# A change to a kernel

A Trainium2 kernel in raw Bass. Each change is traced through the code before it is run; then its result is given, and at the end why.

## The inputs

From the reference program:

~~~python
D_MODEL = 1024
BATCH = 1
SEQ = 512
DEPTH = 1
CHUNK = 64
POOL_WIDTH = D_MODEL // 2
POOL_GROUPS = 4
POOL_GROUP_DIM = POOL_WIDTH // POOL_GROUPS
POOL_WINDOWS = (2, 4, 8, 16)
CONV_WIDTH = D_MODEL // 2
CONV_K = 31
D_FF = 4 * D_MODEL
IN_COLS = POOL_WIDTH + 2 * CONV_WIDTH + 2 * D_MODEL
EPS = 1e-6
NSA_HEADS = 8
NSA_KV_GROUPS = 2
NSA_HPG = NSA_HEADS // NSA_KV_GROUPS
NSA_HEAD_DIM = 64
N_NSA_BRANCH = 3
CMP_LEN = 32
CMP_STRIDE = 16
CMP_HIDDEN = 128
SLC_LEN = 64
SLC_TOPK = 16
WINDOW = 512
Q_BLOCK = 128
FORCE_SCORE = 1.0e4
GLA_HEADS = 4
GLA_DK = 64
GLA_DV = 128
GLA_GATE_RANK = 16
GLA_GATE_TAU = 16.0
GLA_CHUNK = 64
ROPE_THETA = 500000.0
ROPE_DIM = NSA_HEAD_DIM // 4
D_FF_2 = (8 * D_MODEL + 3 * 256 - 1) // (3 * 256) * 256
NEG_INF = -1e30
NSA_Q_COLS = NSA_HEADS * NSA_HEAD_DIM
NSA_KV_COLS = N_NSA_BRANCH * 2 * NSA_KV_GROUPS * NSA_HEAD_DIM
NSA_GATE_COLS = NSA_HEADS * N_NSA_BRANCH
GLA_QK_COLS = GLA_HEADS * GLA_DK
GLA_V_COLS = GLA_HEADS * GLA_DV
def setup_inputs(seed=0):
    out = dict(first_inputs(seed))
    for name, value in second_inputs(seed + 1).items():
        if name != "x":
            out[name + "_2"] = value
    return out
def setup_inputs(seed=0):
    import zlib
    import numpy as np
    out = dict(_drawn_inputs(seed))
    spreads = {}
    factors = {'conv_b': 2.851,
     'conv_ln_b': 5.95,
     'norm_mix_2': 6.48,
     'cmp_pe_k_2': 8.0,
     'cmp_pe_v_2': 38.038,
     'cmp_k_w1_2': 3.97,
     'cmp_k_w2_2': 4.038,
     'gla_gate_b_2': 5.708,
     'gla_norm_2': 8.0,
     'norm_ffn_2': 17.057}
    for name, (base, spread) in spreads.items():
        noise = np.random.default_rng([zlib.crc32(name.encode()), seed]).standard_normal(out[name].shape)
        drawn = base * np.exp(spread * noise) if base else spread * noise
        out[name] = jnp.asarray(drawn.astype(out[name].dtype))
    for name, factor in factors.items():
        out[name] = (out[name] * factor).astype(out[name].dtype)
    return out
~~~

## The kernel

This version passes the check below. Parts that the changes do not touch are left out, as marked.

~~~python
import numpy as np
import concourse.bass as bass
from concourse import mybir
from contextlib import ExitStack
P = 128
T = 512
D = 1024
KT = D // P
TT = T // P
POOL_G = 4
CONV_K = 31
CONV_C = 512
CC = CONV_C // P
EPS = 1e-6
SLAB = 256
HEADS, HD = 8, 64
N_CMP = 31
GLA_H, GLA_DK, GLA_DV = 4, 64, 128
# ... lines 19 to 78 left out
def build(nc, a, out):
    f32, f32r, bf16 = mybir.dt.float32, mybir.dt.float32r, mybir.dt.bfloat16
    ALU, ACT, AX = mybir.AluOpType, mybir.ActivationFunctionType, mybir.AxisListType
    ADD, SUB, MUL, MAX = ALU.add, ALU.subtract, ALU.mult, ALU.max
    def at(name, shape, dt, kb):
        return nc.alloc_sbuf_tensor_at(name, [P] + shape, dt, offset=16512 + int(kb * KB))
    def f(ap):
        return ap.bitcast(f32)
    XT = at("x_T", [KT, T], f32, 0)
    HHI, HLO = at("h_hi", [KT, T], f32r, 16), at("h_lo", [KT, T], f32r, 32)
    RING = 2
    RAW = [at(f"w_raw{i}", [KT, SLAB], f32, 48 + 8 * i) for i in range(RING)]
    WHI = [at(f"w_hi{i}", [KT, SLAB], f32r, 64 + 8 * i) for i in range(RING)]
    WLO = [at(f"w_lo{i}", [KT, SLAB], f32r, 80 + 8 * i) for i in range(RING)]
    CB = 96
# ... lines 94 to 97 left out
    EPSB = at("eps", [1], f32, CB + 3.25)
    SEL = at("group_32nd", [TT], f32, CB + 3.25 + 1 / 32)
    TMP16 = at("pool_head", [16], f32, CB + 3.375)
# ... lines 101 to 106 left out
    SB = 105
    SQ = [at(f"sq{i}", [T], f32, SB + 2 * i) for i in range(2)]
    HS = [at(f"h_now{i}", [T], f32, SB + 4 + 2 * i) for i in range(2)]
    SQA, RS, RSTD = (at(n, [T], f32, SB + 8 + 2 * j) for j, n in enumerate(("sq_sum", "root", "rstd")))
    ROOTR, RSTDR = at("root_rows", [P], f32, SB + 10), at("rstd_rows", [P], f32, SB + 10.5)
    R1 = 119.5
# ... lines 113 to 120 left out
    UPRAW = [at(f"up_raw{i}", [KT, SLAB], f32, R1 + 32 + 16 * i) for i in range(2)]
    UPLO = [at(f"up_lo{i}", [KT, SLAB], f32r, R1 + 32 + 16 * i) for i in range(2)]
    UPHI = [at(f"up_hi{i}", [KT, SLAB], f32r, R1 + 40 + 16 * i) for i in range(2)]
    CHI, CLO = at("conv_hi", [CC, T], f32r, R1 + 64.5), at("conv_lo", [CC, T], f32r, R1 + 72.5)
    PLD = at("pooled", [POOL_G, T], f32, R1 + 64.5)
    UP = [at(f"u_padded{i}", [16 + T], f32, R1 + (72.5, 84.5)[i]) for i in range(2)]
    S2 = [at(f"window_sum{i}", [16 + T], f32, R1 + 74.75 + 2.25 * i) for i in range(2)]
    POOLW = at("pool_w_sb", [POOL_G, P], f32, R1 + 82)
    SG = [at(f"glu_tanh{i}", [T], f32, SB + 4 + 2 * i) for i in range(2)]
    Y = at("y_T", [KT, T], f32, R1 + 66)
    HN = at("h_T", [KT, T], f32, R1 + 66)
# ... lines 132 to 137 stand in the diff
    ctx = ExitStack()
    sems = {}
    def S(name):
        if name not in sems:
            sems[name] = ctx.enter_context(nc.semaphore(name))
        return sems[name]
    raw_ready = [S(f"raw_ready{i}") for i in range(RING)]
    evac = [S(f"evacuated{i}") for i in range(4)]
    PH, s_at, b_at = {}, 0, 0
# ... lines 147 to 151 left out
        PH[name] = (s_at, n, b_at, bps)
        s_at, b_at = s_at + n, b_at + n * bps
    N_SLABS = s_at
    BLOCKS_BEFORE = []
    for s0, n, b0, bps in PH.values():
        BLOCKS_BEFORE += [b0 + j * bps for j in range(n)]
    BLOCKS_BEFORE.append(b_at)
    PIECES = [4 if PH["nsa"][0] + 3 <= s < PH["nsa"][0] + 5 else 2 for s in range(N_SLABS)]
# ... lines 160 to 177 stand in the diff
        return t[:, 0:6, :] if s >= PH["fdown2"][0] else t[:]
    def col(name, j=0, h=False):
        return PV[:, ROW0[name] + j:ROW0[name] + j + 1]
# ... lines 181 to 189 left out
    W1 = [at(f"cmp_w1_{i}", [16, P], f32, R1 + 8 * i) for i in range(2)]
# ... lines 191 to 193 left out
    QG, KG = at("q_gla", [2, T], f32, R1 + 32), at("k_gla", [2, T], f32, R1 + 36)
    VG = at("v_gla", [TT, GLA_H, GLA_DV], f32, R1 + 40)
    CUM, SMALL = at("log_decay", [2, T], f32, R1 + 48), at("lr_and_gates", [T], f32, R1 + 52)
# ... lines 197 to 205 left out
    QR, QT = at("q_raw", [4, T], f32, R1 + 66), at("q_rope", [4, T], f32, R1 + 32)
    KR, VT = at("k_rope", [2, T], f32, R1 + 74), at("v_tokens", [2, TT, P], f32, R1 + 78)
    RAWC = at("kv_cmp_raw", [2, T], f32, R1 + 82)
    COS, SIN = at("cos", [T], f32, SB + 8), at("sin", [T], f32, R1 + 86)
    OBHI, OBLO = at("ob_hi", [4, T], f32r, R1 + 40), at("ob_lo", [4, T], f32r, R1 + 48)
# ... lines 211 to 228 left out
    OAHI, OALO = at("oa_hi", [4, T], f32r, R1 + 66), at("oa_lo", [4, T], f32r, R1 + 32)
# ... lines 230 to 232 left out
    ROOT_TOK, RSTD_TOK = at("out_root", [TT], f32, SB + 12), at("out_rstd", [TT], f32, SB + 12.5)
    OUT_BANKS = M[0:3] + [G[(PH["fdown2"][2] + k) % 4] for k in (7, 4, 5, 6)] + M[0:1]
# ... lines 235 to 238 left out
    def _(sp):
        for t in range(TT):
            sp.dma_start(XTOK[:, t, :], a["x"][0, t * P:(t + 1) * P, :]).then_inc(S(f"x_loaded{t}"), 16)
# ... lines 242 to 255 stand in the diff
                    (raw[:, h:kts, :], w[:, k0 + h:k0 + kts, c0:c0 + SLAB])]
        def run(name, w, k0=0, c0=0, kts=KT):
            s0, n = PH[name][0:2]
# ... lines 259 to 265 stand in the diff
            load(4 + j, halves(4 + j, w_in, 0, SLAB * j))
        for j in range(8):
            load(6 + j, halves(6 + j, w_in, 0, 1536 + SLAB * j))
# ... lines 269 to 275 stand in the diff
            if ch:
                run(f"down{ch - 1}", w_down, k0=KT * (ch - 1))
# ... lines 278 to 291 stand in the diff
        run("merge_b", w_2, c0=C2_MG + D)
        run("merge_a", w_2, c0=C2_MG)
# ... lines 294 to 300 stand in the diff
        w_g, w_u, w_d = (tiles(a[n][0]) for n in ("w_ffn_gate_2", "w_ffn_up_2", "w_ffn_down_2"))
        def gate_up(name, c0):
            s0, n = PH[name][0:2]
            for i in range(n // 2):
                for j, w in enumerate((w_g, w_u)):
                    load(s0 + j + 2 * i, halves(s0 + j + 2 * i, w, 0, c0 + SLAB * i))
# ... lines 307 to 312 left out
        for k in range(KT):
            if k in DVE_TILES:
                sp.wait_ge(S("out_ready"), DVE_TILES.index(k) + 1)
# ... lines 316 to 321 left out
    def _(pe):
        squares = Count(S("sq_used"))
        def gemm(s, m, kts, col0, hi, lo, ready=None):
            pe.wait_ge(evac[m % 4], m // 4 + 1)
            bank, first = G[m % 4], True
            for n, kt in enumerate(kts):
                if ready:
                    ready(n)
                for w, x in ((hi_of, hi), (hi_of, lo), (lo_of, hi)):
                    last = n == len(kts) - 1 and w is lo_of
                    mm = nc.tensor.matmul(bank[:], w(s)[:, kt, col0:col0 + P], x(n), start=first, stop=last)
                    first = False
            mm.then_inc(S("block_full"), 1)
        def slab(s, hi, lo, kts=range(KT), ready=None):
            pe.wait_ge(S("lo_done"), s + 1)
            for b in range(2):
                gemm(s, BLOCKS_BEFORE[s] + b, kts, P * b, hi, lo, ready if b == 0 else None)
        def h(t):
            return lambda n: t[:, n, :]
# ... lines 341 to 360 stand in the diff
            s0, n, _, _ = PH[name]
            n = slabs or n
            for s in range(s0 + lo_slab, s0 + lo_slab + n):
                if new_h and s == s0 + lo_slab:
                    first_slab(s, 2, *new_h)
                else:
                    slab(s, hi, lo, kts, ready)
        def mean_rows(src, start, stop):
            for j in range(TT):
                mm = nc.tensor.matmul(M[0][32 * j:32 * j + 32, 0:P], INV[1024][:, 0:32], src[:, j * P:(j + 1) * P], start=start, stop=stop)
            return mm
        def spread_rstd(bank, n):
            pe.wait_ge(S("rows_inverted"), n)
            for j in range(TT):
                mm = nc.tensor.matmul(bank[:, j * P:(j + 1) * P], SEL[:, j:j + 1].broadcast_to([P, P]), RSTDR[:], start=True, stop=True)
            mm.then_inc(S("rstd_spread"), 1)
        def mean_of_tiles(width, count, bank, ready_sem, base, done_sem, src=None):
            for k in range(count):
                if ready_sem:
                    pe.wait_ge(ready_sem, base + k + 1)
                x = src[:, k, :] if src is not None else SQ[k % 2][:]
                mm = nc.tensor.matmul(bank[:], INV[width][:], x, start=k == 0, stop=k == count - 1)
                if k < count - 1:
                    squares.inc(mm)
            mm.then_inc(done_sem, 1)
        def mean_of_sum(n, last):
            pe.wait_ge(S("sq_added"), KT * (n + 1))
            nc.tensor.matmul(M[0][:], INV[1024][:], SQA[:], start=True, stop=False)
            pe.wait_ge(*last)
            nc.tensor.matmul(M[0][:], INV[1024][:], SQ[1][:], start=False, stop=True).then_inc(S("mean_ready"), 1)
# ... lines 391 to 404 left out
        nc.tensor.matmul(M[0][:], INV[D][:], DIAG[:].rearrange("p t n -> p (t n)"), start=True, stop=True).then_inc(S("mean_ready"), 1)
# ... lines 406 to 411 left out
        run("in", h(HHI), h(HLO), lo_slab=12, slabs=2)
        def half_depth(name, j, hi, lo):
            s0, _, b0, _ = PH[name]
            pe.wait_ge(S("lo_done"), s0 + j + 1)
            for b in range(4):
# ... lines 417 to 424 stand in the diff
        pe.wait_ge(S("conv_done"), CC)
        mean_of_tiles(512, CC, M[0], None, 0, S("ln_mean"), src=CV)
        half_depth("pool_out", 0, PHI, PLO)
        mean_of_tiles(512, CC, M[1], S("lsq_ready"), 0, S("ln_var"), src=PLD)
        half_depth("pool_out", 1, PHI, PLO)
        pe.wait_ge(S("clo_ready"), CC)
        for j in range(2):
            half_depth("conv_out", j, CHI, CLO)
        hlo = KT
        run("wo", h(HHI), h(HLO), ready=h_ready(hlo))
        pe.wait_ge(S("sq_added"), KT)
        mean_rows(SQA[:], True, False)
        pe.wait_ge(S("wo_squared"), KT)
        mean_rows(SQ[1][:], False, True).then_inc(S("mean_ready"), 1)
        spread_rstd(M[1], 1)
        hlo += KT
        def first_up():
# ... lines 442 to 454 left out
            mm.then_inc(S("mean_ready"), 1)
            for b in range(4):
                if b == 1:
                    spread_rstd(M[2], 2)
                for k in range(KT):
                    pe.wait_ge(S("hlo_ready"), hlo + k + 1)
                    mm = nc.tensor.matmul(G[(m + b) % 4][:], hi_of(s + b // 2)[:, k, P * (b % 2):P * (b % 2) + P], HLO[:, k, :],
                                          start=False, stop=k == KT - 1)
                mm.then_inc(S("block_full"), 1)
        first_up()
        run("up0", h(HHI), h(HLO), lo_slab=2, slabs=2)
        for ch in range(4):
            if ch:
                run(f"up{ch}", h(HHI), h(HLO))
            if ch:
# ... lines 470 to 477 stand in the diff
                misc[b].wait(pe)
            misc[b].n += 1
            return M[b]
        hlo = H2
        s0, _, m0, _ = PH["small"]
# ... lines 483 to 490 stand in the diff
            mm = nc.tensor.transpose(b1[:, t * 64:t * 64 + 64], SMALL[0:64, t * P:(t + 1) * P], IDENT[0:64, 0:64])
# ... lines 492 to 499 stand in the diff
            mm.then_inc(S(sem), 1)
        def v_head(hd):
            pe.wait_ge(*evac_at(BLOCKS_BEFORE[s0 + 3] + hd))
            to_tokens(VS[hd % 2], take(hd), "v_T")
        plain(4)
        v_head(0)
        v_head(1)
        plain(5)
# ... lines 508 to 642 left out
        sM, _, mM, _ = PH["merge_a"]
        def gate_matmuls(i, first, count):
            for x in range(first, first + count):
                bl, kt, n = x // 24, x % 24 // 3, x % 3
                m, s = mM + bl + 4 * i, sM + bl // 2 + 2 * i
                if x % 48 == 0:
# ... lines 649 to 656 stand in the diff
        def scores(step, g):
            t, q = step // 4, step % 4
            bank, w = take(g), t * P
            qs = QT[64 * g:64 * g + 64, q, w:w + P]
# ... lines 661 to 705 left out
        s0, _, b0, _ = PH["branch2"]
        for k in range(4):
            misc[k].wait(pe)
        for j in range(4):
            pe.wait_ge(S("lo_done"), s0 + j + 1)
            for b in range(4):
                hi, lo = ((OAHI, OALO), (OBHI, OBLO))[b % 2]
# ... lines 713 to 744 left out
    def _(act):
        for dst, src in [(IDENT[:], a["c_ident"]), (ROWS_T[0:N_ROWS, :], a["rows"]),
                         (CROWS_T[0:CONV_K * CC, :], a["conv_w"][0].rearrange("k (c p) -> (k c) p", p=P))]:
            act.dma_start(dst, src).then_inc(S("rows_loaded"), 16)
        for dst, src in [(RECIP[:], a["c_recip"].rearrange("p (g n) -> p g n", n=16)),
# ... lines 750 to 752 left out
            act.dma_start(dst, src).then_inc(S("consts_loaded"), 16)
        act.dma_start(POOLW[:], a["pool_w"][0].rearrange("g c d -> c g d")).then_inc(S("pool_w_loaded"), 16)
        root = Count(S("root_ready"))
# ... lines 756 to 763 stand in the diff
        def squares(used, x_base):
            for k in range(KT):
                act.wait_ge(S("x_ready"), x_base + k + 1)
                if k >= 2:
                    act.wait_ge(S("sq_used"), used + k - 1)
                nc.scalar.activation(SQ[k % 2][:], XT[:, k, :], ACT.Square).then_inc(S("sq_ready"), 1)
        def take_root(bank, sem, value):
            act.wait_ge(sem, value)
            root.inc(nc.scalar.activation(RS[:], bank[:], ACT.Sqrt, bias=EPSB[:]))
        def h_hi(base):
            for k in range(KT):
                act.wait_ge(S("hs_ready"), base + k + 1)
                nc.scalar.activation(HHI[:, k, :], HN[:, k, :], ACT.Copy).then_inc(S("hhi_ready"), 1)
        def run(name, evacuate, lo_slab=0, slabs=None):
            s0, n, b0, bps = PH[name]
            n = slabs or n
# ... lines 780 to 787 stand in the diff
        for t in range(TT):
            act.wait_ge(S(f"x_loaded{t}"), 16)
            if t:
                act.wait_ge(S("x_squared"), t)
            nc.scalar.activation(XSQ[:], XTOK[:, t, :], ACT.Square, accum_out=SUM4[:, t:t + 1]).then_inc(S("x_squared"), 1)
        act.wait_ge(S("x_squared"), TT)
        root.inc(nc.scalar.activation(ROOT4[:], SUM4[:], ACT.Sqrt, scale=1.0 / D, bias=EPSB[:]))
        for k in range(4):
            act.wait_ge(S("x_transposed"), k + 1)
            nc.scalar.activation(XT[:, k, :], G[k][:], ACT.Copy).then_inc(evac[k], 1)
        split_hi(0)
        h_hi(0)
        def merge_gate(j, m, i):
            full(m, i, 4)
            nc.scalar.activation(GT[:, j + (m - j - 12) + 4 * i, :], G[m % 4][:], ACT.Tanh, scale=0.5).then_inc(evac[m % 4], 1)
# ... lines 803 to 857 left out
        s0, _, b0, _ = PH["wo"]
# ... lines 859 to 871 left out
        def root_of_rows(n):
            act.wait_ge(S("mean_ready"), n)
            nc.scalar.activation(ROOTR[:], M[0][:, 0:P], ACT.Sqrt, bias=EPSB[:]).then_inc(S("rows_rooted"), 1)
# ... lines 875 to 892 left out
        def first_copy(j, m, i):
            full(m, i, 4)
            nc.scalar.activation(Y[:, j + 4 * i, :], G[m % 4][:], ACT.Copy).then_inc(evac[m % 4], 1)
        def last_square(base):
            def evacuate(j, m, i):
                act.wait_ge(*evac_at(m, i, 4))
                act.wait_ge(S("sq_added"), base + max(j, 1) + 4 * i)
                nc.scalar.activation(SQ[j % 2][:], Y[:, j + 4 * i, :], ACT.Square).then_inc(S("ysq_ready"), 1)
            return evacuate
        run("up0", up_evac(0))
        run("up1", up_evac(1))
        run("down0", first_copy)
        run("up2", up_evac(2))
# ... lines 906 to 915 stand in the diff
        def split(j):
            split_hi(s0 + j)
# ... lines 918 to 928 stand in the diff
            act.wait_ge(read[2 + j], 1)
            same.inc(A_(SQ[j][:], QL[:, j, :], ACT.Abs))
        act.wait_ge(S("ones_ready"), 1)
        for j in range(2):
            same.wait(act, 1)
            same.inc(A_(SQ[j][:], SQ[j][:], ACT.Exp, scale=-1.0))
# ... lines 935 to 944 stand in the diff
        def v_out(hd):
            act.wait_ge(S("v_T"), hd + 1)
            A_(VG[:, :, hd, :], M[hd][:].rearrange("p (c d) -> p c d", d=P), ACT.Copy).then_inc(read[hd], 1)
        for hd in range(2):
            v_out(hd)
        for hd in range(2):
            copy_out(m0 + 7 + hd, VS[hd][:])
        split(6)
        def r_out(hd):
            full(m0 + 9 + hd)
            A_(RG[:, hd, :], G[(m0 + 9 + hd) % 4][:], ACT.Tanh, scale=0.5).then_inc(S("r_tanh"), 1)
# ... lines 956 to 1045 left out
        sM, _, mM, _ = PH["merge_a"]
# ... lines 1047 to 1072 left out
        s0 = PH["branch2"][0]
# ... lines 1074 to 1087 left out
        def gate_up(name, ch):
            s0, n, b0, _ = PH[name]
# ... lines 1090 to 1105 left out
        s0, _, b0, _ = PH["fdown2"]
# ... lines 1107 to 1124 left out
    def _(dve):
        V = nc.vector
# ... lines 1127 to 1135 left out
        def split_lo(s):
            if s < N_SLABS:
                dve.wait_ge(S("hi_done"), s + 1)
                V.tensor_tensor(part(lo_of(s), s), part(raw_of(s), s), f(part(hi_of(s), s)), SUB).then_inc(S("lo_done"), 1)
        def full(m, i=0, per=0):
            dve.wait_ge(S("block_full"), m + 1 + i * per)
        def invert(root_at, used=None):
            dve.wait_ge(S("root_ready"), root_at)
            if used:
                dve.wait_ge(*used)
            rstd.inc(V.reciprocal(RSTD[:], RS[:]))
            rstd.wait(dve)
        def h_lo(base, gain, hi_base=None):
            hi_base = base if hi_base is None else hi_base
            for k in range(KT):
                V.scalar_tensor_tensor(HN[:, k, :], XT[:, k, :], col(gain, k), RSTD[:], MUL, MUL).then_inc(S("hs_ready"), 1)
# ... lines 1152 to 1160 stand in the diff
            dve.wait_ge(S("y_scaled"), scaled[0] + KT)
            V.tensor_tensor(XT[:, KT - 1, :], XT[:, KT - 1, :], Y[:, KT - 1, :], ADD).then_inc(S("x_ready"), 1)
            scaled[0] += KT
        scaled = [0]
        def run(name, evacuate, lo_slab=0, slabs=None):
            s0, n, b0, bps = PH[name]
            n = slabs or n
# ... lines 1168 to 1175 stand in the diff
        V.tensor_copy(PV[:, 0:N_ROWS], M[1][:, 0:N_ROWS]).then_inc(S("cols_ready"), 1)
        V.tensor_scalar(CW[:, 0:CONV_K * CC], M[2][:, 0:CONV_K * CC], 0.5, None, MUL).then_inc(S("cols_ready"), 1)
        for k in range(4, KT):
            dve.wait_ge(S("x_transposed"), k + 1)
            V.tensor_copy(XT[:, k, :], M[k - 4][:]).then_inc(S("x_upper"), 1)
# ... lines 1181 to 1187 left out
        dve.wait_ge(S("mean_ready"), 1)
# ... lines 1189 to 1304 left out
            V.scalar_tensor_tensor(HLO[:, k, :], HS[k % 2][:], 0.5, f(HHI[:, k, :]), MUL, SUB).then_inc(S("hlo_ready"), 1)
# ... lines 1306 to 1312 left out
        def merge(name, hi_base, scale):
            s0, n, b0, bps = PH[name]
            for i in range(n // 2):
                for j in range(2):
                    split_lo(s0 + j + 1 + 2 * i)
                    for q in range(2):
                        k = 2 * j + q
                        for side in range(2):
                            m = b0 + 4 * j + 2 * q + side
                            full(m, i, 8)
                            gt = GT[:, k + 4 * i + KT * side, :]
                            V.scalar_tensor_tensor(gt, gt, 1.0, G[m % 4][:], ADD, MUL).then_inc(evac[m % 4], 1)
                    for q in range(2):
                        k = 2 * j + q
                        dve.wait_ge(S("hhi_ready"), hi_base + k + 1 + 4 * i)
                        V.scalar_tensor_tensor(HLO[:, k + 4 * i, :], HS[k % 2][:], scale, f(HHI[:, k + 4 * i, :]), MUL, SUB).then_inc(S("hlo_ready"), 1)
        def nothing(j, m, i):
            pass
        run("wo", nothing)
        for s in EARLY:
            split_lo(s)
        def invert_rows(n):
            dve.wait_ge(S("rows_rooted"), n)
            V.reciprocal(RSTDR[:], ROOTR[:]).then_inc(S("rows_inverted"), 1)
        invert_rows(1)
        dve.wait_ge(S("rstd_spread"), 1)
        mw = PH["wo"][2]
        dve.wait_ge(*evac_at(mw + KT - 1))
        for k in range(KT):
            V.scalar_tensor_tensor(Y[:, k, :], Y[:, k, :], col("norm_mix_post", k), M[1][:], MUL, MUL).then_inc(S("y_scaled"), 1)
            if k:
                dve.wait_ge(S("y_scaled"), k)
                V.tensor_tensor(XT[:, k - 1, :], XT[:, k - 1, :], Y[:, k - 1, :], ADD).then_inc(S("x_ready"), 1)
        dve.wait_ge(S("y_scaled"), KT)
        V.tensor_tensor(XT[:, KT - 1, :], XT[:, KT - 1, :], Y[:, KT - 1, :], ADD).then_inc(S("x_ready"), 1)
        for k in range(KT):
            dve.wait_ge(S("hhi_ready"), 2 * KT + k + 1)
            V.scalar_tensor_tensor(HLO[:, k, :], XT[:, k, :], col("norm_mlp_pre", k), f(HHI[:, k, :]), MUL, SUB).then_inc(S("hlo_ready"), 1)
# ... lines 1351 to 1353 left out
        def up_evac(ch):
            def evacuate(j, m, i):
                r = ch * KT + j + 4 * i
                full(m, i, 4)
                V.scalar_tensor_tensor(RL[j % 2][:], G[m % 4][:], 0.0, RSTD[:], MAX, MUL).then_inc(evac[m % 4], 1)
                dve.wait_ge(S("fhi_ready"), r + 1)
                V.tensor_tensor(FLO[ch % 2][:, j + 4 * i, :], FF[j % 2][:], f(FHI[ch % 2][:, j + 4 * i, :]), SUB).then_inc(S("hlo_ready"), 1)
            return evacuate
        def add_block(j, m, i):
            full(m, i, 4)
            y = Y[:, j + 4 * i, :]
            V.tensor_tensor(y, y, G[m % 4][:], ADD).then_inc(evac[m % 4], 1)
        run("up0", up_evac(0))
        run("up1", up_evac(1))
        run("down0", nothing)
        run("up2", up_evac(2))
        run("down1", add_block)
# ... lines 1371 to 1388 stand in the diff
        for j in range(2):
            dve.wait_ge(S("decay_in"), j + 1)
            V.tensor_scalar(QL[:, j, :], M[2 + j][:], col("gla_gate_b_2", j), None, ADD).then_inc(read[2 + j], 1)
        dve.wait_ge(S("gla_consts"), 32)
        for j in range(2):
            dve.wait_ge(S("softplus_ready"), j + 1)
# ... lines 1395 to 1401 stand in the diff
            dve.wait_ge(S("r_tanh"), hd + 1)
            V.scalar_tensor_tensor(RG[:, hd, :], RG[:, hd, :], 1.0, G[m % 4][:], ADD, MUL).then_inc(evac[m % 4], 1)
        r_gate(0)
        r_gate(1)
        split(7)
        r_gate(2)
        r_gate(3)
        def distance(l):
            n = P >> l if l < LEVELS else P
            at_ = n // 2 - 1 if l < LEVELS else P - 1
            for j in range(2):
# ... lines 1413 to 1416 left out
                V.tensor_tensor(chunks(HS[j][:], n), c, c[:, :, at_:at_ + 1].broadcast_to([P, T // n, n]), SUB).then_inc(S("dd_ready"), 1)
# ... lines 1418 to 1467 left out
        for n in range(6):
            dst = KR[:, n, :] if n < 2 else QT[:, n - 2, :]
# ... lines 1470 to 1553 left out
        for k in range(4):
            dve.wait_ge(S("oa_hi_ready"), k + 1)
            V.tensor_tensor(OALO[:, k, :], M[k][:], f(OAHI[:, k, :]), SUB).then_inc(read[k], 1)
        merge("branch2", 4 * KT, 0.5)
        def add_to_x(j, m, i):
            full(m, i, 4)
# ... lines 1560 to 1566 stand in the diff
            s0, n, b0, _ = PH[name]
            for i in range(n // 2):
                for j in range(2):
                    split_lo(s0 + j + 1 + 2 * i)
                    for b in range(2):
                        m = b0 + 2 * j + b
                        if j == 0:
                            dve.wait_ge(S("ffn_tanh"), KT * ch + b + 1 + 2 * i)
                            dve.wait_ge(*evac_at(m - 2, i, 4))
                            V.scalar_tensor_tensor(HS[b][:], SQ[b][:], 1.0, G[m % 4][:], ADD, MUL).then_inc(evac[m % 4], 1)
                        else:
                            k = KT * ch + b
                            full(m, i, 4)
                            dve.wait_ge(*evac_at(m - 2, i, 4))
                            dve.wait_ge(S("hlo_ready"), fbase + k - 1 + 2 * i)
                            V.tensor_tensor(FG[b][:], HS[b][:], G[m % 4][:], MUL).then_inc(evac[m % 4], 1)
# ... lines 1583 to 1590 left out
        s0, _, b0, _ = PH["fdown2"]
# ... lines 1592 to 1607 left out
    def _(pool):
        Q = nc.gpsimd
        Q.memset(VP[:, :, 0:30], 0.0).then_inc(S("pads_ready"), 1)
        gstep = Count(S("gpsimd_step"))
        def window_sum(g):
            pool.wait_ge(*evac_at(2 * CC + g))
            src = UP[g % 2]
            for l in range(g + 1):
                sh, lo = 1 << l, (2 << l) - 1
                dst = S2[l % 2]
# ... lines 1618 to 1626 left out
                src = dst
# ... lines 1628 to 1632 left out
        def merge_sum(name, base, lo_base):
            s0, n, b0, bps = PH[name]
            for i in range(n // 2):
                for k in range(4):
# ... lines 1637 to 1640 left out
                    Q.tensor_tensor(HS[k % 2][:], GT[:, k + 4 * i, :], GT[:, KT + k + 4 * i, :], ADD).then_inc(S("merged_ready"), 1)
        for k in range(KT):
            pool.wait_ge(*evac_at(PH["pool_out"][2] + k))
            pool.wait_ge(*evac_at(PH["conv_out"][2] + k))
            if k >= 2:
                pool.wait_ge(S("hlo_ready"), KT + k - 1)
            Q.tensor_tensor(HS[k % 2][:], GT[:, k, :], GT[:, KT + k, :], ADD).then_inc(S("merged_ready"), 1)
        def add_squares(n, mean_at, ready):
            pool.wait_ge(S("mean_ready"), mean_at)
            Q.memset(SQA[:], 0.0).then_inc(S("sq_added"), 1)
            for j in range(KT - 1):
                pool.wait_ge(*ready(j))
                pool.wait_ge(S("sq_added"), KT * n + 1 + j)
                Q.tensor_tensor(SQA[:], SQA[:], SQ[j % 2][:], ADD).then_inc(S("sq_added"), 1)
        b0 = PH["wo"][2]
# ... lines 1656 to 1669 stand in the diff
        def decayed_k(l, at_):
            for j in range(2):
                pool.wait_ge(S("decay_ready"), at_ + j + 1)
                if l:
                    pool.wait_ge(S("level_full"), 4 * l)
                Q.tensor_tensor(KL[:, j, :], KG[:, j, :], SQ[j][:], MUL).then_inc(S("kl_ready"), 1)
# ... lines 1676 to 1678 left out
        for i, n in enumerate(("cmp_k_w2_2", "cmp_v_w2_2")):
            pool.dma_start(W2[i][:], a[n][0]).then_inc(S("cmp_loaded"), 16)
        pool.wait_ge(S("rope_loaded"), 32)
        for n in range(6):
# ... lines 1683 to 1686 left out
            Q.tensor_tensor(HS[n % 2][:], x, COS[:], MUL).then_inc(S("cos_ready"), 1)
# ... lines 1688 to 1693 left out
        Q.memset(VBD[:], 0.0).then_inc(S("blocks_zero"), 1)
        Q.memset(OTMP[:], 0.0).then_inc(S("oa_added"), 1)
        sM = PH["merge_a"][0]
        for i in range(2):
            for t in range(TT):
                if t % 2 == 0:
# ... lines 1700 to 1706 stand in the diff
        add_squares(2, 5, lambda j: (S("ysq_ready"), KT + j + 1))
        add_squares(3, 6, lambda j: (S("ysq_ready"), 2 * KT + j + 1))
    ctx.close()
# ... lines 1710 to 1726 left out
~~~

## The check

Each version is built for the chip and then run in the instruction-level simulator with its race detector on. The run must end, and the outputs must be finite and agree with the reference within bounds. A version can fail by a data race, a semaphore race, a deadlock, NaN or inf, wrong values, a read of memory that it has not written, or a refusal by the build. The simulator fills memory that was never written with NaN and refuses most reads of bytes that still belong to an earlier tile. The race detector takes semaphore waits and drains, with what follows from them, as order. Queue order serves between TensorE's matmuls and transposes, except in the row-tile case below; on another engine it does not order a compute instruction's write after an earlier compute instruction's read, whatever the distance. It also counts as data races, when nothing orders them, two engines on one PSUM bank and 32-partition quadrant, reads included; two matmuls from different row tiles of one tiling mode into one bank and quadrant; and two Pool instructions in which different Q7 cores both read or both write the same 16 partitions, the cores being counted from each operand's start partition. A wait on an engine's compute instruction covers its earlier compute instructions. Most reads of SBUF or PSUM bytes last written under another tensor's name are refused, padding included.

## Change 1, to the kernel above

~~~diff
--- before.py
+++ after.py
@@ -132,6 +132,9 @@
     FHI = [at(f"f_hi{i}", [KT, T], f32r, R1 + 32 * i) for i in range(2)]
     FLO = [at(f"f_lo{i}", [KT, T], f32r, R1 + 16 + 32 * i) for i in range(2)]
     RL = [at(f"relu{i}", [T], f32, SB + 4 + 2 * i) for i in range(2)]
+    SMRAW, SMLO = at("small_raw", [KT, P], f32, SB + 4), at("small_lo", [KT, P], f32r, SB + 4)
+    SMHI = at("small_hi", [KT, P], f32r, R1 + 82)
+    UHI, ULO = at("u_hi", [KT, T], f32r, R1), at("u_lo", [KT, T], f32r, R1 + 16)
     FF = [at(f"f_now{i}", [T], f32, SB + 2 * i) for i in range(2)]
     G = [nc.alloc_psum_tensor(f"gemm{i}", [P, T], f32) for i in range(4)]
     M = [nc.alloc_psum_tensor(f"misc{i}", [P, T], f32) for i in range(4)]
@@ -160,18 +163,22 @@
     def raw_full(s):
         if s in EARLY:
             return S(f"up_raw_ready{EARLY[s]}"), 32
-        return raw_ready[s % RING], 16 * sum(PIECES[x] for x in range(s % RING, s + 1, RING) if x not in EARLY)
+        return raw_ready[SLOT[s]], 16 * sum(PIECES[x] for x in range(s + 1) if x not in EARLY and SLOT[x] == SLOT[s])
     def wide(t):
         return t[:].rearrange("p k c -> p (k c)").rearrange("p (k c) -> p k c", c=2 * SLAB)
     def evac_at(m, i=0, per=0):
         return evac[m % 4], m // 4 + 2 + i * (per // 4)
-    EARLY = {PH["up0"][0] + 1: 0, PH["up0"][0] + 2: 1}
+    EARLY = {PH["up0"][0] + 1: 0, PH["up0"][0] + 2: 1, PH["small"][0]: 2}
+    EARLY_RAW, EARLY_HI, EARLY_LO = UPRAW + [SMRAW], UPHI + [SMHI], UPLO + [SMLO]
+    RING_SLABS = [s for s in range(N_SLABS) if s not in EARLY]
+    SLOT = {s: r % RING for r, s in enumerate(RING_SLABS)}
+    PREV = {s: RING_SLABS[r - RING] for r, s in enumerate(RING_SLABS) if r >= RING}
     def raw_of(s):
-        return UPRAW[EARLY[s]] if s in EARLY else RAW[s % RING]
+        return EARLY_RAW[EARLY[s]] if s in EARLY else RAW[SLOT[s]]
     def hi_of(s):
-        return UPHI[EARLY[s]] if s in EARLY else WHI[s % RING]
+        return EARLY_HI[EARLY[s]] if s in EARLY else WHI[SLOT[s]]
     def lo_of(s):
-        return UPLO[EARLY[s]] if s in EARLY else WLO[s % RING]
+        return EARLY_LO[EARLY[s]] if s in EARLY else WLO[SLOT[s]]
     def part(t, s):
         if s == PH["small"][0]:
             return t[:, :, 0:P]
@@ -242,14 +249,17 @@
         def load(s, pieces):
             assert len(pieces) == PIECES[s]
             if s in EARLY:
-                sp.wait_ge(S("block_full"), PH["wo"][2])
+                if s == PH["small"][0]:
+                    sp.wait_ge(S("fhi_ready"), 4 * KT)
+                else:
+                    sp.wait_ge(S("block_full"), PH["wo"][2])
                 for dst, src in pieces:
                     sp.dma_start(dst, src).then_inc(S(f"up_raw_ready{EARLY[s]}"), 16)
                 return
-            if s >= RING:
-                sp.wait_ge(S("lo_done"), s - 1)
+            if s in PREV:
+                sp.wait_ge(S("lo_done"), PREV[s] + 1)
             for dst, src in pieces:
-                sp.dma_start(dst, src).then_inc(raw_ready[s % RING], 16)
+                sp.dma_start(dst, src).then_inc(raw_ready[SLOT[s]], 16)
         def halves(s, w, k0, c0, kts=KT):
             h, raw = kts // 2, raw_of(s)
             return [(raw[:, 0:h, :], w[:, k0:k0 + h, c0:c0 + SLAB]),
@@ -259,7 +269,7 @@
             for j in range(n):
                 load(s0 + j, halves(s0 + j, w, k0, c0 + SLAB * j, kts))
         for c in range(CC):
-            raw = RAW[c % RING]
+            raw = raw_of(c)
             load(c, [(raw[:, :, 0:P], w_in[:, :, 512 + c * P:512 + (c + 1) * P]),
                      (raw[:, :, P:SLAB], w_in[:, :, 1024 + c * P:1024 + (c + 1) * P])])
         for j in range(2):
@@ -269,7 +279,7 @@
         for name, w in (("pool_out", w_po), ("conv_out", w_co)):
             for j in range(2):
                 s = PH[name][0] + j
-                load(s, [(wide(RAW[s % RING])[:, k:k + 2, :], w[:, k:k + 2, 2 * SLAB * j:2 * SLAB * (j + 1)]) for k in (0, 2)])
+                load(s, [(wide(raw_of(s))[:, k:k + 2, :], w[:, k:k + 2, 2 * SLAB * j:2 * SLAB * (j + 1)]) for k in (0, 2)])
         run("wo", w_o)
         for ch in range(4):
             run(f"up{ch}", w_up, c0=1024 * ch)
@@ -278,14 +288,14 @@
         run("down3", w_down, k0=KT * 3)
         w_2 = tiles(a["w_in_2"][0])
         s0 = PH["small"][0]
-        raw = RAW[s0 % RING]
+        raw = raw_of(s0)
         load(s0, [(raw[:, :, 0:32], w_2[:, :, C2_LR:C2_LR + 32]),
                   (raw[:, :, 32:P], w_2[:, :, C2_GATE:C2_GATE + 96])])
         for j, c0 in enumerate((C2_QG, C2_KG, C2_VG, C2_VG + SLAB, C2_RG, C2_RG + SLAB,
                                 C2_KV, C2_KV + SLAB, C2_KV + 2 * SLAB)):
             load(s0 + 1 + j, halves(s0 + 1 + j, w_2, 0, c0))
         for j in range(2):
-            raw = RAW[(s0 + 10 + j) % RING]
+            raw = raw_of(s0 + 10 + j)
             load(s0 + 10 + j, [(raw[:, :, :].rearrange("p k (b g d) -> p k b g d", b=2, g=2)[:, :, b, g, :],
                                 w_2[:, :, g * 4 * HD + (2 * j + b) * HD:g * 4 * HD + (2 * j + b + 1) * HD])
                                for b in range(2) for g in range(2)])
@@ -294,7 +304,7 @@
         w_ua, w_ub = tiles(a["w_up_nsa_2"][0]), tiles(a["w_up_gla_2"][0])
         s0 = PH["branch2"][0]
         for j in range(4):
-            raw = RAW[(s0 + j) % RING]
+            raw = raw_of(s0 + j)
             load(s0 + j, [(raw[:, 0:4, :], w_ua[:, :, SLAB * j:SLAB * (j + 1)]),
                           (raw[:, 4:8, :], w_ub[:, :, SLAB * j:SLAB * (j + 1)])])
         run("wout", tiles(a["w_out_2"][0]))
@@ -341,20 +351,20 @@
         def h_ready(base):
             return lambda n: pe.wait_ge(S("hlo_ready"), base + n + 1)
         def first_slab(s, blocks, hi_base, lo_base):
-            par, m = s % RING, BLOCKS_BEFORE[s]
+            m = BLOCKS_BEFORE[s]
             pe.wait_ge(S("lo_done"), s + 1)
             for b in range(blocks):
                 pe.wait_ge(evac[(m + b) % 4], (m + b) // 4 + 1)
             for k in range(KT):
                 pe.wait_ge(S("hhi_ready"), hi_base + k + 1)
                 for b in range(blocks):
-                    for w in (WHI, WLO):
-                        nc.tensor.matmul(G[(m + b) % 4][:], w[par][:, k, P * b:P * b + P], HHI[:, k, :],
-                                         start=k == 0 and w is WHI, stop=False)
+                    for w in (hi_of, lo_of):
+                        nc.tensor.matmul(G[(m + b) % 4][:], w(s)[:, k, P * b:P * b + P], HHI[:, k, :],
+                                         start=k == 0 and w is hi_of, stop=False)
             for b in range(blocks):
                 for k in range(KT):
                     pe.wait_ge(S("hlo_ready"), lo_base + k + 1)
-                    mm = nc.tensor.matmul(G[(m + b) % 4][:], WHI[par][:, k, P * b:P * b + P], HLO[:, k, :],
+                    mm = nc.tensor.matmul(G[(m + b) % 4][:], hi_of(s)[:, k, P * b:P * b + P], HLO[:, k, :],
                                           start=False, stop=k == KT - 1)
                 mm.then_inc(S("block_full"), 1)
         def run(name, hi, lo, kts=range(KT), ready=None, lo_slab=0, slabs=None, new_h=None):
@@ -417,8 +427,8 @@
                 m = b0 + 4 * j + b
                 pe.wait_ge(evac[m % 4], m // 4 + 1)
                 for k in range(4):
-                    for n, (w, x) in enumerate(((WHI, hi), (WHI, lo), (WLO, hi))):
-                        mm = nc.tensor.matmul(G[m % 4][:], wide(w[(s0 + j) % RING])[:, k, P * b:P * b + P], x[:, k, :],
+                    for n, (w, x) in enumerate(((hi_of, hi), (hi_of, lo), (lo_of, hi))):
+                        mm = nc.tensor.matmul(G[m % 4][:], wide(w(s0 + j))[:, k, P * b:P * b + P], x[:, k, :],
                                               start=k == 0 and n == 0, stop=k == 3 and n == 2)
                 mm.then_inc(S("block_full"), 1)
         pe.wait_ge(S("pool_lo_ready"), POOL_G)
@@ -470,8 +480,11 @@
                 c = ch - 1
                 run(f"down{c}", h(FHI[c % 2]), h(FLO[c % 2]), ready=h_ready(hlo + KT * (c + 1)))
         run("down3", h(FHI[1]), h(FLO[1]), ready=h_ready(hlo + KT * 4))
-        mean_of_sum(1, (S("ysq_ready"), KT))
-        mean_of_tiles(1024, KT, M[0], S("sq_ready"), 0, S("mean_ready"))
+        pe.wait_ge(S("sq_added"), 2 * KT)
+        mean_rows(SQA[:], True, False)
+        pe.wait_ge(S("ysq_ready"), KT)
+        mean_rows(SQ[1][:], False, True).then_inc(S("mean_ready"), 1)
+        spread_rstd(M[1], 3)
         misc = [Count(x) for x in read]
         def take(b):
             if misc[b].n or misc[b].extra:
@@ -483,8 +496,29 @@
         def plain(j):
             s = s0 + j
             slab(s, h(HHI), h(HLO))
-        first_slab(s0, 1, 3 * KT, hlo)
-        plain(1)
+        def first_in():
+            blocks = [(s0, 0, m0), (s0 + 1, 0, m0 + 1), (s0 + 1, P, m0 + 2)]
+            pe.wait_ge(S("lo_done"), s0 + 2)
+            for _, _, m in blocks:
+                pe.wait_ge(evac[m % 4], m // 4 + 1)
+            for k in range(KT):
+                pe.wait_ge(S("u_hi_ready"), k + 1)
+                for s, c0, m in blocks:
+                    for w in (hi_of, lo_of):
+                        nc.tensor.matmul(G[m % 4][:], w(s)[:, k, c0:c0 + P], UHI[:, k, :],
+                                         start=k == 0 and w is hi_of, stop=False)
+            for k in range(KT):
+                pe.wait_ge(S("x1_squared"), KT + k + 1)
+                mm = mean_rows(Y[:, k, :], k == 0, k == KT - 1)
+            mm.then_inc(S("mean_ready"), 1)
+            for n, (s, c0, m) in enumerate(blocks):
+                if n == 1:
+                    spread_rstd(M[2], 4)
+                for k in range(KT):
+                    pe.wait_ge(S("u_lo_ready"), k + 1)
+                    mm = nc.tensor.matmul(G[m % 4][:], hi_of(s)[:, k, c0:c0 + P], ULO[:, k, :], start=False, stop=k == KT - 1)
+                mm.then_inc(S("block_full"), 1)
+        first_in()
         pe.wait_ge(*evac_at(m0))
         b1 = take(1)
         for t in range(TT):
@@ -492,8 +526,8 @@
         mm.then_inc(S("gates_T"), 1)
         for j in range(2):
             nc.tensor.matmul(take(2 + j)[:], W2G[0:16, j * P:(j + 1) * P], SMALL[0:16, :], start=True, stop=True).then_inc(S("decay_in"), 1)
-        plain(2)
-        plain(3)
+        slab(s0 + 2, h(UHI), h(ULO))
+        slab(s0 + 3, h(HHI), h(HLO), ready=h_ready(hlo))
         def to_tokens(src, bank, sem):
             for t in range(TT):
                 mm = nc.tensor.transpose(bank[:, t * P:(t + 1) * P], src[:, t * P:(t + 1) * P], IDENT[:])
@@ -649,8 +683,8 @@
                     pe.wait_ge(S("lo_done"), s + 1)
                 if x % 24 == 0:
                     pe.wait_ge(evac[m % 4], m // 4 + 1)
-                w, y = ((WHI, HHI), (WHI, HLO), (WLO, HHI))[n]
-                mm = nc.tensor.matmul(G[m % 4][:], w[s % RING][:, kt, P * (bl % 2):P * (bl % 2) + P], y[:, kt, :],
+                w, y = ((hi_of, HHI), (hi_of, HLO), (lo_of, HHI))[n]
+                mm = nc.tensor.matmul(G[m % 4][:], w(s)[:, kt, P * (bl % 2):P * (bl % 2) + P], y[:, kt, :],
                                       start=x % 24 == 0, stop=x % 24 == 23)
                 if x % 24 == 23:
                     mm.then_inc(S("block_full"), 1)
@@ -756,8 +790,8 @@
         def split_hi(s):
             if s < N_SLABS:
                 act.wait_ge(*raw_full(s))
-                if s >= RING and s not in EARLY:
-                    act.wait_ge(S("block_full"), BLOCKS_BEFORE[s - 1])
+                if s in PREV:
+                    act.wait_ge(S("block_full"), BLOCKS_BEFORE[PREV[s] + 1])
                 nc.scalar.activation(part(hi_of(s), s), part(raw_of(s), s), ACT.Copy).then_inc(S("hi_done"), 1)
         def full(m, i=0, per=0):
             act.wait_ge(S("block_full"), m + 1 + i * per)
@@ -780,8 +814,12 @@
             s0, b0 = s0 + lo_slab, b0 + lo_slab * bps
             for i in range(n // 2):
                 for j in range(2):
-                    if s0 + 2 * i + j + 1 not in EARLY:
-                        split_hi(s0 + 2 * i + j + 1)
+                    s = s0 + 2 * i + j + 1
+                    if s == PH["small"][0]:
+                        split_hi(s)
+                        split_hi(s + 1)
+                    elif s not in EARLY:
+                        split_hi(s)
                     for b in range(bps):
                         evacuate(bps * j + b, b0 + bps * j + b, i)
         act.wait_ge(S("eps_ready"), 1)
@@ -906,10 +944,21 @@
         run("down1", nothing)
         run("up3", up_evac(3))
         run("down2", nothing)
-        run("down3", last_square(KT))
-        take_root(M[0], S("mean_ready"), 4)
-        squares(2 * (CC - 1), KT)
-        take_root(M[0], S("mean_ready"), 5)
+        square = last_square(KT)
+        def last_of_down(j, m, i):
+            if j + 4 * i == KT - 1:
+                nc.scalar.activation(TMP16[:, 0:1], EPSB[:], ACT.Sqrt)
+            square(j, m, i)
+        run("down3", last_of_down)
+        root_of_rows(4)
+        split_hi(PH["small"][0] + 2)
+        for k in range(KT):
+            act.wait_ge(S("x_ready"), KT + k + 1)
+            nc.scalar.activation(UHI[:, k, :], XT[:, k, :], ACT.Copy, scale=col("norm_mix_2", k)).then_inc(S("u_hi_ready"), 1)
+            nc.scalar.activation(Y[:, k, :], XT[:, k, :], ACT.Square).then_inc(S("x1_squared"), 1)
+        root_of_rows(5)
+        act.wait_ge(S("rstd_spread"), 4)
+        nc.scalar.activation(RSTD[:], M[2][:], ACT.Copy).then_inc(S("mlp_rstd"), 1)
         h_hi(KT)
         s0, _, m0, _ = PH["small"]
         A_, same = nc.scalar.activation, Count(S("scalar_step"))
@@ -918,11 +967,7 @@
         def copy_out(m, dst, func=ACT.Copy, **kw):
             full(m)
             A_(dst, G[m % 4][:], func, **kw).then_inc(evac[m % 4], 1)
-        split(1)
-        copy_out(m0, SMALL[:])
-        split(2)
-        for j in range(2):
-            copy_out(m0 + 1 + j, QG[:, j, :], scale=GLA_DK ** -0.5)
+        split(3)
         act.wait_ge(S("gates_T"), 1)
         A_(GTH[:], M[1][:, 0:TT * 64].rearrange("p (t n) -> p t n", n=64)[:, :, 32:56], ACT.Tanh, scale=0.5).then_inc(read[1], 1)
         for j in range(2):
@@ -935,10 +980,9 @@
         for j in range(2):
             same.wait(act, 1 - j)
             A_(HS[j][:], SQ[j][:], ACT.Ln, bias=ONEB[:]).then_inc(S("softplus_ready"), 1)
-        split(3)
-        for j in range(2):
-            copy_out(m0 + 3 + j, KG[:, j, :])
         split(4)
+        act.wait_ge(*evac_at(m0 + 3))
+        act.wait_ge(*evac_at(m0 + 4))
         for hd in range(2):
             copy_out(m0 + 5 + hd, VS[hd][:])
         split(5)
@@ -1152,9 +1196,9 @@
             for k in range(KT):
                 dve.wait_ge(S("hhi_ready"), hi_base + k + 1)
                 V.tensor_tensor(HLO[:, k, :], HN[:, k, :], f(HHI[:, k, :]), SUB).then_inc(S("hlo_ready"), 1)
-        def residual(gain):
+        def residual(gain, factor):
             for k in range(KT):
-                V.scalar_tensor_tensor(Y[:, k, :], Y[:, k, :], col(gain, k), RSTD[:], MUL, MUL).then_inc(S("y_scaled"), 1)
+                V.scalar_tensor_tensor(Y[:, k, :], Y[:, k, :], col(gain, k), factor[:], MUL, MUL).then_inc(S("y_scaled"), 1)
                 if k:
                     dve.wait_ge(S("y_scaled"), scaled[0] + k)
                     V.tensor_tensor(XT[:, k - 1, :], XT[:, k - 1, :], Y[:, k - 1, :], ADD).then_inc(S("x_ready"), 1)
@@ -1168,8 +1212,12 @@
             s0, b0 = s0 + lo_slab, b0 + lo_slab * bps
             for i in range(n // 2):
                 for j in range(2):
-                    if s0 + j + 1 + 2 * i not in EARLY:
-                        split_lo(s0 + j + 1 + 2 * i)
+                    s = s0 + j + 1 + 2 * i
+                    if s == PH["small"][0]:
+                        split_lo(s)
+                        split_lo(s + 1)
+                    elif s not in EARLY:
+                        split_lo(s)
                     for b in range(bps):
                         evacuate(bps * j + b, b0 + bps * j + b, i)
         dve.wait_ge(S("rows_transposed"), 2)
@@ -1371,18 +1419,35 @@
         run("up3", up_evac(3))
         run("down2", add_block)
         run("down3", add_block)
-        invert(3, (S("hs_ready"), KT))
+        invert_rows(3)
+        dve.wait_ge(S("rstd_spread"), 3)
         dve.wait_ge(S("ysq_ready"), KT)
-        residual("norm_mlp_post")
-        invert(4, (S("y_scaled"), 2 * KT))
-        h_lo(7 * KT, "norm_mix_2", 3 * KT)
+        residual("norm_mlp_post", M[1])
+        for k in range(KT):
+            dve.wait_ge(S("u_hi_ready"), k + 1)
+            V.scalar_tensor_tensor(ULO[:, k, :], XT[:, k, :], col("norm_mix_2", k), f(UHI[:, k, :]), MUL, SUB).then_inc(S("u_lo_ready"), 1)
+        invert_rows(4)
         s0, _, m0, _ = PH["small"]
+        split_lo(s0 + 2)
+        dve.wait_ge(S("mlp_rstd"), 2)
+        def scaled_out(m, dst, by=1.0):
+            full(m)
+            V.scalar_tensor_tensor(dst, G[m % 4][:], by, RSTD[:], MUL, MUL).then_inc(evac[m % 4], 1)
+        scaled_out(m0, SMALL[:])
+        for k in range(KT):
+            V.scalar_tensor_tensor(HN[:, k, :], XT[:, k, :], col("norm_mix_2", k), RSTD[:], MUL, MUL).then_inc(S("hs_ready"), 1)
+        for j in range(2):
+            scaled_out(m0 + 1 + j, QG[:, j, :], GLA_DK ** -0.5)
+        for k in range(KT):
+            dve.wait_ge(S("hhi_ready"), 3 * KT + k + 1)
+            V.tensor_tensor(HLO[:, k, :], HN[:, k, :], f(HHI[:, k, :]), SUB).then_inc(S("hlo_ready"), 1)
+        split_lo(s0 + 3)
+        for j in range(2):
+            scaled_out(m0 + 3 + j, KG[:, j, :])
         def split(j):
             split_lo(s0 + j)
         def chunks(ap, n=P):
             return ap.rearrange("p (c n) -> p c n", n=n)
-        split(1)
-        split(2)
         dve.wait_ge(read[1], 1)
         V.tensor_scalar(GATES[:], GTH[:], 0.5, 0.5, MUL, ADD).then_inc(S("gates_ready"), 1)
         dve.wait_ge(S("masks_small"), 1)
@@ -1395,7 +1460,7 @@
             step.inc(V.scalar_tensor_tensor(QL[:, j, :], QL[:, j, :], 0.0, HS[j][:], ALU.min, SUB))
             step.wait(dve)
             V.tensor_tensor_scan(CUM[:, j, :], RESET[:], QL[:, j, :], 0.0, MUL, ADD).then_inc(S("cum_ready"), 1)
-        for j in range(3, 7):
+        for j in range(4, 7):
             split(j)
         def r_gate(hd):
             m = m0 + 9 + hd
@@ -1560,7 +1625,7 @@
             x = XT[:, j + 4 * i, :]
             V.tensor_tensor(x, x, G[m % 4][:], ADD).then_inc(evac[m % 4], 1)
         run("wout", add_to_x)
-        invert(5, (S("hs_ready"), 2 * KT))
+        invert(3, (S("hs_ready"), 2 * KT))
         h_lo(H2 + 2 * KT, "norm_ffn_2", 5 * KT)
         fbase = H2 + 3 * KT
         def gate_up(name, ch):
@@ -1656,14 +1721,18 @@
         add_squares(0, 1, lambda j: evac_at(b0 + j))
         add_squares(1, 3, lambda j: (S("ysq_ready"), j + 1))
         pool.wait_ge(S("block_full"), PH["small"][2])
+        cmp_w = []
         for i, n in enumerate(("cmp_k_w1_2", "cmp_v_w1_2")):
-            pool.dma_start(W1[i][:], a[n][0].rearrange("(j p) h -> p j h", p=P)).then_inc(S("cmp_loaded"), 16)
+            cmp_w.append((W1[i], n))
         pool.dma_start(LEV32[:], a["c_level"].rearrange("p (l t) -> p l t", t=P)).then_inc(S("gla_consts"), 16)
         pool.dma_start(RESET[:], a["c_reset"]).then_inc(S("gla_consts"), 16)
         pool.dma_start(SIN[:], a["c_sin"]).then_inc(S("rope_loaded"), 16)
         pool.wait_ge(S("gla_consts"), 32)
         Q.tensor_copy(LEVM[:], LEV32[:]).then_inc(S("masks_small"), 1)
         Q.memset(ONEB[:], 1.0).then_inc(S("ones_ready"), 1)
+        pool.wait_ge(S("block_full"), BLOCKS_BEFORE[PH["small"][0] + 3])
+        for dst, n in cmp_w:
+            pool.dma_start(dst[:], a[n][0].rearrange("(j p) h -> p j h", p=P)).then_inc(S("cmp_loaded"), 16)
         Q.memset(A[:], 0.0).then_inc(S("attn_zero"), 1)
         pool.wait_ge(S("mean_ready"), 5)
         pool.dma_start(COS[:], a["c_cos"]).then_inc(S("rope_loaded"), 16)
@@ -1700,7 +1769,7 @@
                     s = sM + t // 2 + 1 + 2 * i
                     pool.wait_ge(S("hi_done"), s + 1)
                     pool.wait_ge(S("lo_done"), s)
-                    Q.tensor_tensor(WLO[s % RING][:], RAW[s % RING][:], f(WHI[s % RING][:]), SUB).then_inc(S("lo_done"), 1)
+                    Q.tensor_tensor(lo_of(s)[:], raw_of(s)[:], f(hi_of(s)[:]), SUB).then_inc(S("lo_done"), 1)
                 pool.wait_ge(read[3], 17 + t + 1 + 4 * i)
                 Q.tensor_tensor(OA[:, t, :], OA[:, t, :], OTMP[:], ADD).then_inc(S("oa_added"), 1)
         merge_sum("branch2", KT, H2 + KT)
~~~

### Trace

1. The hunks in order:
- Tensors: adds SMRAW/SMLO (SB+4, 4 KiB), SMHI (R1+82, 4 KiB), UHI/ULO (R1, R1+16).
- Slab maps: `EARLY` gains the key `PH["small"][0]: 2`. SLOT, PREV and RING_SLABS replace `s % RING`.
- SP: the small slab waits on `fhi_ready` 4*KT. Ring loads wait on `lo_done` PREV+1. Raw buffers are named through `raw_of`.
- PE: hi_of/lo_of replace WHI/WLO. The post-down3 mean becomes rows in M[0] and a spread into M[1]. `first_in` uses UHI, ULO, M[0], M[2].
- ACT: `split_hi` uses PREV, and `run` splits small and small+1 together. There is a Sqrt into TMP16, then `root_of_rows` 4 and 5, writes to UHI, and squares into Y. RSTD is copied from M[2]. Several copies go away.
- DVE: `residual` takes a factor, `run` splits small and small+1 together, then ULO, `invert_rows` 3 and 4, `scaled_out`, HN and HLO. `invert(5, ...)` becomes `invert(3, ...)`.
- Pool: the W1 DMAs move later, and the merge_a split uses the maps.

2. New tensors' bytes. SMRAW is 8*128*4 = 4096 bytes, SB+4 to SB+8, over HS, RL and SG. Could it overwrite RL while in use? Its load waits for `fhi_ready` 32. DVE writes RL[j % 2], and the printed DVE consumer after `fhi_ready` reads FF and FHI, not RL. The ACT body that reads RL is left out. On what is printed, the FHI write follows it, so the load looks ordered. SMHI at R1+82 to R1+86 starts where Y and HN end (R1+66 + 16).

3. UHI and ULO lie on FHI[0] and FLO[0], last read by down2. ACT writes UHI after `x_ready` KT+k+1, and DVE raises that after `add_block` has waited for every down3 block. PE orders down2 before down3, so this closes.

4. Y and HN share bytes. ACT squares into Y[k] after `x_ready` KT+k+1, which is raised by the ADD that read Y[k]. PE reads Y after `x1_squared` KT+k+1. DVE writes HN after `mlp_rstd` 2, which follows `rstd_spread` 4, later on PE than the mean matmuls. Closed by `dve.wait_ge(S("mlp_rstd"), 2)`.

5. PSUM. `residual` reads M[1]. The transposes into M[1] come after `pe.wait_ge(*evac_at(m0))`, and `scaled_out(m0, ...)` raises that behind `residual` on DVE. M[2] is read by the RSTD copy before `mlp_rstd` 2, so `take(2)` is ordered by the same wait. M[0] is rewritten by PE only after `u_hi_ready` 8 and `x1_squared`, both behind `root_of_rows(4)`.

6. Counts. `mean_ready` still gets 4 and 5 in this stretch, so the Pool wait on 5 keeps its meaning, and SQA is free for COS by then. Two `root_ready` increments are gone, so `invert(5)` becoming `invert(3)` is consistent. `rows_inverted` goes 1, 2, 3, 4, with `spread_rstd(M[1], 3)` and `spread_rstd(M[2], 4)` matching.

7. Ring map. With up0+1, up0+2 and small removed, each ring slab takes alternate slots. PREV is the slab two earlier in the ring. `block_full >= BLOCKS_BEFORE[PREV[s] + 1]` frees its weights and `lo_done >= PREV[s] + 1` frees its raw bytes. `raw_full` sums pieces over the same slot. This is consistent as long as splits run in slab order on both engines.

8. Split order around small. In ACT `run("down3")`, i=1, j=1 gives s = s0+4 = small, which leads to `split_hi(small)` and `split_hi(small+1)`. DVE does the same. The intended place for small is therefore the last trip of down3. Does any other line iterate `EARLY`?

9. One printed DVE line does, after `run("wo", nothing)`, and no hunk alters it:
`for s in EARLY:` / `split_lo(s)`.
Before the change the keys were up0+1 and up0+2. After it they are up0+1, up0+2 and small, in dict order. The guard in `split_lo` is only `if s < N_SLABS`, which small satisfies. The third trip emits `dve.wait_ge(S("hi_done"), small + 1)` before `invert_rows(1)`.

10. Can `hi_done` reach small+1 while DVE stands there? `hi_done` rises by one per `split_hi`, so slabs 0 to small must all be split by ACT.
- Splitting small needs `raw_full(small)` = (`up_raw_ready2`, 32).
- Its two DMAs are issued by SP after `sp.wait_ge(S("fhi_ready"), 4 * KT)`.
- `fhi_ready` 32 stands for all 32 blocks of the up phases. Evacuating each G bank there is DVE's work: `V.scalar_tensor_tensor(RL[j % 2][:], G[m % 4][:], ...).then_inc(evac[m % 4], 1)`.
- That instruction is in `run("up0", up_evac(0))`, later on DVE's queue than the blocked wait.

11. Does PE offer another path? After wo, PE executes `spread_rstd(M[1], 1)`, which waits on `rows_inverted` 1. Only `invert_rows(1)` on DVE raises that, and it too is behind the wait. PE stops there. With no up blocks computed and no RL written, the activations into FHI lack their inputs. SP, in order, also holds at small's load. The cycle is DVE on `hi_done`, ACT on the small DMA or on earlier DVE output, SP on `fhi_ready`, then DVE again.

12. Could a left-out ACT line hide this? Lines 859 to 871 may split the early slabs. If they iterate EARLY as well, ACT waits for `up_raw_ready2` 32 at the same early point and the cycle is only shorter. If they do not, step 10 still holds. No unseen ACT order can supply `fhi_ready` 32 from blocks whose RL DVE has not written.

13. Pool's moved W1 load waits on `block_full` BLOCKS_BEFORE[small+3], after PE has read UHI and ULO through slab s0+2. That guards the R1 overlap and is sound, but lies beyond the stall.

14. Weighing. The overlays, PSUM banks and renumbered semaphores close on the printed waits. The extra key in `EARLY` reaches an unchanged loop that queues small's lo split on DVE right after wo, ahead of the work its operands depend on. This is independent of timing and is met on every schedule, before any of the new arithmetic. The forecast is a deadlock.

Verdict before the run: it deadlocks (chance of passing: 3 in 100).

### Result

The version deadlocked.

~~~text
DeadlockException: Deadlock detected!
simulate(): machine quiescent with 36 timeline(s) still parked — deadlock:
  core 0 I-10178: parked on SemWait { wait: SyncWait { sync_type: semaphore, id: 191, ant_name: Some("hi_done"), wait_mode: sem_ge_imm, wait_value: Some(55), wait_reg: None }, receive_overhead_ns: 7 }
  core 0 I-11864: parked on SemWait { wait: SyncWait { sync_type: semaphore, id: 131, ant_name: Some("mean_ready"), wait_mode: sem_ge_imm, wait_value: Some(3), wait_reg: None }, receive_overhead_ns: 35 }
  core 0 I-1839: parked on SemWait { wait: SyncWait { sync_type: semaphore, id: 145, ant_name: Some("rows_inverted"), wait_mode: sem_ge_imm, wait_value: Some(1), wait_reg: None }, receive_overhead_ns: 29 }
  core 0 I-285: parked on SemWait { wait: SyncWait { sync_type: semaphore, id: 114, ant_name: Some("lo_done"), wait_mode: sem_ge_imm, wait_value: Some(26), wait_reg: None }, receive_overhead_ns: 0 }
[cut]
~~~

## Trying a fix

Step 9 found it: the wait for `hi_done` 55 is `split_lo` of slab 54, small; PE's `rows_inverted` 1 stands behind it. The list is cut. `EARLY` must keep two keys, since an unprinted ACT loop likely walks it too; a separate map serves small's buffers.

~~~diff
--- before.py
+++ after.py
@@ -162,22 +162,23 @@
     PIECES = [4 if PH["nsa"][0] + 3 <= s < PH["nsa"][0] + 5 else 2 for s in range(N_SLABS)]
     def raw_full(s):
-        if s in EARLY:
-            return S(f"up_raw_ready{EARLY[s]}"), 32
-        return raw_ready[SLOT[s]], 16 * sum(PIECES[x] for x in range(s + 1) if x not in EARLY and SLOT[x] == SLOT[s])
+        if s in OWN:
+            return S(f"up_raw_ready{OWN[s]}"), 32
+        return raw_ready[SLOT[s]], 16 * sum(PIECES[x] for x in range(s + 1) if x not in OWN and SLOT[x] == SLOT[s])
     def wide(t):
         return t[:].rearrange("p k c -> p (k c)").rearrange("p (k c) -> p k c", c=2 * SLAB)
     def evac_at(m, i=0, per=0):
         return evac[m % 4], m // 4 + 2 + i * (per // 4)
-    EARLY = {PH["up0"][0] + 1: 0, PH["up0"][0] + 2: 1, PH["small"][0]: 2}
+    EARLY = {PH["up0"][0] + 1: 0, PH["up0"][0] + 2: 1}
+    OWN = {**EARLY, PH["small"][0]: 2}
     EARLY_RAW, EARLY_HI, EARLY_LO = UPRAW + [SMRAW], UPHI + [SMHI], UPLO + [SMLO]
-    RING_SLABS = [s for s in range(N_SLABS) if s not in EARLY]
+    RING_SLABS = [s for s in range(N_SLABS) if s not in OWN]
     SLOT = {s: r % RING for r, s in enumerate(RING_SLABS)}
     PREV = {s: RING_SLABS[r - RING] for r, s in enumerate(RING_SLABS) if r >= RING}
     def raw_of(s):
-        return EARLY_RAW[EARLY[s]] if s in EARLY else RAW[SLOT[s]]
+        return EARLY_RAW[OWN[s]] if s in OWN else RAW[SLOT[s]]
     def hi_of(s):
-        return EARLY_HI[EARLY[s]] if s in EARLY else WHI[SLOT[s]]
+        return EARLY_HI[OWN[s]] if s in OWN else WHI[SLOT[s]]
     def lo_of(s):
-        return EARLY_LO[EARLY[s]] if s in EARLY else WLO[SLOT[s]]
+        return EARLY_LO[OWN[s]] if s in OWN else WLO[SLOT[s]]
     def part(t, s):
         if s == PH["small"][0]:
@@ -249,5 +250,5 @@
         def load(s, pieces):
             assert len(pieces) == PIECES[s]
-            if s in EARLY:
+            if s in OWN:
                 if s == PH["small"][0]:
                     sp.wait_ge(S("fhi_ready"), 4 * KT)
@@ -255,5 +256,5 @@
                     sp.wait_ge(S("block_full"), PH["wo"][2])
                 for dst, src in pieces:
-                    sp.dma_start(dst, src).then_inc(S(f"up_raw_ready{EARLY[s]}"), 16)
+                    sp.dma_start(dst, src).then_inc(S(f"up_raw_ready{OWN[s]}"), 16)
                 return
             if s in PREV:
~~~

After `wo`, DVE now splits only slabs 23 and 24 and reaches `invert_rows(1)`. Small is split once on each engine, inside `down3`, while `OWN` keeps its buffers and leaves it out of the ring. `hi_done` and `lo_done` then follow slab order. The remaining risk is a left-out line that still uses slab parity, and an overlay or race in the later code that the stall hid. Chance of passing: 77 in 100.

The patched version passed the check.

The run confirms that `EARLY` with two keys removes the stall and that the rest of change 1 passes; the patched version was not run on a chip. The patch cures the fault and gives up nothing of the change, at the price of a second map. "`EARLY` must keep two keys" is too strong: its ground was a guess at left-out ACT lines, and each loop over `EARLY`, the printed DVE one and any left-out one, could instead have skipped small. No other printed loop walks `EARLY`.

## Why change 1 failed

The rule comes from the code and the Trainium skill's page "Debugging Trainium Hangs": a wait whose increment depends on work queued behind it is unsatisfiable. A chip running these waits would hang too (not run).

Before the change, `EARLY` held only two slabs of `up0`, whose loads wait for `block_full` at `PH["wo"][2]`. That count is reached before the DVE loop, so both of its trips could be met.

The trace in hindsight. Step 9 decided it, by finding the unchanged loop over `EARLY`; steps 10 and 11 showed why DVE and PE cannot go on.

Step 11 is false in "SP, in order, also holds at small's load". SP is parked on `lo_done` 26, the wait before slab 27's load, since that slab's `PREV` is 25; small is slab 54. The same step's cycle, with "SP on `fhi_ready`", is wrong for the same reason: SP never reaches that wait.

Step 12 weighs two cases of left-out ACT lines. The runs did not need to settle which holds, since the stall follows in both.

The overlays and counts of steps 2 to 6 come after the stall, so only the patched version reached them, and it passed.

To carry over. When a change adds a key to a table such as `EARLY`, find every loop over that table, unchanged ones included. Check that each wait the new trip queues can be met by work not queued behind it.
